# A change to a kernel

A Trainium2 kernel in raw Bass. Each change is traced through the code before it is run; then its result is given, and at the end why.

## The inputs

From the reference program:

~~~python
D_MODEL = 1024
BATCH = 1
SEQ = 512
DEPTH = 2
DEC_BATCH = 1
DEC_SEQ = 2048
PAST_LEN = 128
H_A = 6
HEAD_A = 64
A_W = H_A * HEAD_A
LORA_W = 64
LORA_A = 64
DECAY_SCALE = math.exp(-0.5)
H_B = 6
D_NOPE = 64
D_ROPE = 32
D_QK = D_NOPE + D_ROPE
D_V = 64
B_W = H_B * D_V
Q_RANK = 192
KV_RANK = 128
ROPE_THETA = 10000.0
Q_BLOCK = 128
C_GROUPS = 4
C_W = 256
C_GW = C_W // C_GROUPS
CHUNK = 128
D_MIX = A_W + B_W + C_W
CONV_W = 3
A_CONV_COLS = 3 * A_W + 2 * LORA_W + 2 * LORA_A
IN_COLS = A_CONV_COLS + A_W + Q_RANK + KV_RANK + D_ROPE + B_W + 3 * C_W
NORM_EPS = 1e-6
GN_EPS = 64e-5
kernel_name = "hybrid_rwkv7_mla_gmlp_encoder"
_drawn_inputs = setup_inputs
def setup_inputs(seed: int = 0) -> dict:
    key = jax.random.key(seed)
    ks = jax.random.split(key, 32)
    n = lambda i, shape: jax.random.normal(ks[i], shape, jnp.float32)
    D = D_MODEL
    conv_base = jnp.array([0.25, 1.0, 0.25], jnp.float32)[None, :, None]
    return {
        'x_prompt': n(0, (BATCH, SEQ, D)),
        'x_sample': n(1, (DEC_BATCH, DEC_SEQ, D)),
        'c_prompt': n(2, (BATCH, D)),
        'c_sample': n(3, (DEC_BATCH, D)),
        'norm_w': 1.0 + 0.02 * n(4, (DEPTH, D)),
        'ada_w': n(5, (DEPTH, D, 3 * D)) * (0.5 * D ** -0.5),
        'ada_b': 0.1 * n(6, (DEPTH, 3 * D)),
        'w_in': n(7, (DEPTH, D, IN_COLS)) * D ** -0.5,
        'conv_a': conv_base + 0.1 * n(8, (DEPTH, CONV_W, A_CONV_COLS)),
        'decay_w0': 0.5 * n(9, (DEPTH, 2, A_W)),
        'decay_up': n(10, (DEPTH, 2, LORA_W, A_W)) * (0.5 * LORA_W ** -0.5),
        'iclr_a0': 0.5 * n(11, (DEPTH, 2, A_W)),
        'iclr_up': n(12, (DEPTH, 2, LORA_A, A_W)) * (0.5 * LORA_A ** -0.5),
        'k_k': 0.85 + 0.05 * n(13, (DEPTH, A_W)),
        'k_a': 1.0 + 0.05 * n(14, (DEPTH, A_W)),
        'r_k': 0.1 * n(15, (DEPTH, H_A, HEAD_A)),
        'gn_w': 1.0 + 0.02 * n(16, (DEPTH, A_W)),
        'gn_b': 0.02 * n(17, (DEPTH, A_W)),
        'q_norm_w': 1.0 + 0.02 * n(18, (DEPTH, Q_RANK)),
        'w_uq': n(19, (DEPTH, Q_RANK, H_B * D_QK)) * Q_RANK ** -0.5,
        'kv_norm_w': 1.0 + 0.02 * n(20, (DEPTH, KV_RANK)),
        'w_ukv': n(21, (DEPTH, KV_RANK, H_B * (D_NOPE + D_V))) * KV_RANK ** -0.5,
        'qk_q_norm_w': 1.0 + 0.02 * n(22, (DEPTH, D_QK)),
        'qk_k_norm_w': 1.0 + 0.02 * n(23, (DEPTH, D_QK)),
        'sgu_ln_w': 1.0 + 0.02 * n(24, (DEPTH, C_W)),
        'sgu_ln_b': 0.02 * n(25, (DEPTH, C_W)),
        'w_s': n(26, (DEPTH, C_GROUPS, CHUNK, CHUNK)) * (0.5 * CHUNK ** -0.5),
        'b_s': 1.0 + 0.1 * n(27, (DEPTH, C_GROUPS, CHUNK)),
        'w_out': n(28, (DEPTH, D_MIX, D)) * D_MIX ** -0.5,
    }
def setup_inputs(seed=0):
    import zlib
    import numpy as np
    out = dict(_drawn_inputs(seed))
    spreads = {}
    factors = {'norm_w': 3.784,
     'decay_up': 3.206,
     'k_k': 200.0,
     'k_a': 3.819,
     'gn_w': 187.608,
     'gn_b': 190.743,
     'q_norm_w': 26.461,
     'w_uq': 3.477,
     'kv_norm_w': 29.683,
     'qk_q_norm_w': 29.965,
     'qk_k_norm_w': 27.729,
     'sgu_ln_w': 52.528,
     'sgu_ln_b': 48.112,
     'b_s': 12.842}
    for name, (base, spread) in spreads.items():
        noise = np.random.default_rng([zlib.crc32(name.encode()), seed]).standard_normal(out[name].shape)
        drawn = base * np.exp(spread * noise) if base else spread * noise
        out[name] = __import__('jax').numpy.asarray(drawn.astype(out[name].dtype))
    for name, factor in factors.items():
        out[name] = (out[name] * factor).astype(out[name].dtype)
    return out
~~~

## The kernel

This version passes the check below. Parts that the changes do not touch are left out, as marked.

~~~python
import itertools
import math
from contextlib import ExitStack, contextmanager
import numpy as np
import concourse.bass as bass
from concourse import mybir
F32 = mybir.dt.float32
ALU = mybir.AluOpType
ACT = mybir.ActivationFunctionType
AX = mybir.AxisListType
P = 128
D = 1024
KD = D // P
T0, T1 = 512, 2048
T = T0 + T1
G = 512
NG = T // G
TPG = G // P
NT = T // P
LAYERS = 2
HA, DH = 6, 64
BA = HA * DH // P
CH = 64
NCONV = 11
NFB = NCONV + BA
WF = NFB * P
DECAY = math.exp(-0.5)
HB, DQK, DN, DR, DV = 6, 96, 64, 32, 64
QR, KVR = 192, 128
CW, CG, CGW = 256, 4, 64
Z_CQ, Z_CKV, Z_KR, Z_GB, Z_U, Z_V, Z_GC, WT = 0, 192, 320, 352, 736, 992, 1248, 1504
LEVELS = (2, 4, 8, 16, 32)
C_NORM, C_ADAB, C_CONV, C_W0, C_A0, C_KK, C_KA, C_RK, C_GNW, C_GNB, C_QN, C_KVN, C_BS, C_ALL = np.cumsum(
    [0, 8, 16, 33, 6, 6, 3, 3, 3, 3, 3, 2, 1, 4]).tolist()
R_GATE, R_QKW, R_LNW, R_LNB, R_ALL = np.cumsum([0, 1024, 12 * DQK, CW, CW]).tolist()
# ... lines 36 to 55 stand in the diff
def stage(nc, names):
    with ExitStack() as ctx:
        sems = [ctx.enter_context(nc.semaphore(f"{n}_{next(STAGES)}")) for n in names.split()]
        with nc.Block() as block:
            yield (block, *sems)
        for s in sems:
            nc.sync.sem_clear(s)
        nc.all_engine_barrier()
class Chain:
    def __init__(self, eng, sem):
        self.eng, self.sem, self.n = eng, sem, 0
# ... lines 67 to 70 left out
    def wait(self, n=None):
        self.eng.wait_ge(self.sem, self.n if n is None else n)
def build(nc, d):
    ctx = ExitStack()
    with ctx:
        def sb(name, shape, c=ctx):
            return c.enter_context(nc.sbuf_tensor(name, shape, F32))
        ps = ctx.enter_context(nc.psum_tensor("ps", [P, 8, 512], F32))
        kc = sb("kc", [P, K_ALL])
        col = sb("col", [P, C_ALL])
        amod = sb("amod", [P, NG, 2, KD])
        eps = sb("eps", [P, 4])
        ident = kc[:, K_ID:K_ID + P]
        sems = dict(nc=nc, d=d, ps=ps, kc=kc, col=col, amod=amod, eps=eps, ident=ident)
        zero = sb("zero", [P, NFB, 2])
        with stage(nc, "copied loaded constant") as (block, copied, loaded, setd):
            @block.sync
            def _(sp):
                sp.dma_start(kc[:, :], d["consts"]).then_inc(loaded, 16)
                sp.dma_start(d["xs"], d["x"]).then_inc(copied, 16)
                sp.wait_ge(loaded, 16)
                sp.wait_ge(setd, 3)
                for c in (0, T + 2):
                    sp.dma_start(d["zf"].rearrange("(m p) t -> p m t", p=P)[:, :, c:c + 2], zero[:, :, :]).then_inc(copied, 16)
                sp.wait_ge(copied, 48)
            @block.vector
            def _(v):
                v.memset(zero[:, :, :], 0.0).then_inc(setd, 1)
                v.memset(eps[:, 0:3], -0.5).then_inc(setd, 1)
# ... lines 100 to 107 stand in the diff
            out_projection(l, **sems)
        with stage(nc, "copied") as (block, copied):
            @block.sync
            def _(sp):
                sp.dma_start(d["out"], d["xs"]).then_inc(copied, 16)
                sp.wait_ge(copied, 16)
def modulation(l, nc, d, ps, kc, col, amod, eps, ident):
    with ExitStack() as ctx:
        ada = ctx.enter_context(nc.sbuf_tensor("mod_ada", [P, KD, 3 * D], F32))
        ct = ctx.enter_context(nc.sbuf_tensor("mod_ct", [P, KD, 2], F32))
# ... lines 118 to 121 left out
        with stage(nc, "arrived silu modulated gates sent chain") as (
                block, arrived, silu, modulated, gates, sent, chain):
            @block.sync
            def _(sp):
                sp.dma_start(ct[:, :, :], d["c"]).then_inc(arrived, 16)
                sp.dma_start(col[:, :], d["cols"][bass.ds(l * P, P), :]).then_inc(arrived, 16)
                sp.dma_start(gb[:, :], d["rows"][bass.ds(l, 1), R_GATE:R_GATE + D].to_broadcast([2, D])).then_inc(arrived, 16)
                for h in range(2):
                    sp.dma_start(ada[:, 4 * h:4 * h + 4, :],
                                 d["ada_w"][:, bass.ds(l * KD + 4 * h, 4), :]).then_inc(arrived, 16)
                sp.wait_ge(gates, 2)
                for g in range(NG):
                    s = min(g, 1)
                    sp.dma_start(d["gate"][g:g + 1, :], gr[s:s + 1, :]).then_inc(sent, 16)
                sp.wait_ge(sent, 16 * NG)
            @block.scalar
            def _(a):
                a.wait_ge(arrived, 16 * 5)
                a.activation(sg[:, :, :], ct[:, :, :], ACT.Silu).then_inc(silu, 1)
            @block.tensor
            def _(pe):
# ... lines 143 to 147 left out
                last.then_inc(modulated, 1)
# ... lines 149 to 153 left out
                last.then_inc(modulated, 1)
            @block.vector
            def _(v):
                ch = Chain(v, chain)
                v.wait_ge(modulated, 1)
                v.wait_ge(arrived, 16 * 5)
                ch.link(v.tensor_tensor(mc[:, :, :], ps[:, 0, 0:32].rearrange("p (m s) -> p m s", s=2),
                                        col[:, C_ADAB:C_ADAB + 16].unsqueeze(2).to_broadcast([P, 16, 2]), ALU.add))
                ch.wait()
                for g in range(NG):
                    s = min(g, 1)
                    v.tensor_copy(amod[:, g, 1, :], mc[:, 0:8, s])
                    v.scalar_tensor_tensor(amod[:, g, 0, :], mc[:, 8:16, s], 1.0, col[:, C_NORM:C_NORM + 8],
                                           ALU.add, ALU.mult)
                v.wait_ge(modulated, 2)
# ... lines 169 to 278 stand in the diff
        dup = sb("dup", [P, 2, BA * P])
        halo = sb("halo", [P, 2])
        km = sb("km", [P, BA])
        rkb = sb("rkb", [P, BA, P])
        kk = sb("kk", [P, BA, G])
        tmp = sb("tmp", [P, BA, G])
        sg = sb("sg", [P, BA, G])
# ... lines 286 to 294 stand in the diff
            uses.add(("bonus", m), "dve")
        for e in range(2):
            for m in range(BA):
                uses.add(("w", e, m), "act")
            for m in range(BA):
                uses.add(("a", e, m), "act")
        with stage(nc, "up chain") as (block, up, chain):
            @block.sync
# ... lines 303 to 309 stand in the diff
                for m in range(BA):
# ... lines 311 to 352 stand in the diff
                            a.wait_ge(filled, uses.ready(("w", e, m)))
                            a.activation(sg[:, m, :], ps[:, uses.bank(("w", e, m)), :], ACT.Sigmoid,
                                         bias=col[:, C_W0 + e * BA + m:C_W0 + e * BA + m + 1]).then_inc(act_out, 1)
                        for m in range(BA):
# ... lines 357 to 390 stand in the diff
                    v.tensor_copy(halo[:, :], kc[:, K_HALO:K_HALO + 2 * NG].rearrange("p (g s) -> p g s", s=2)[:, bass.ds(g, 1), :].rearrange("p g s -> p (g s)")).then_inc(chain, 1)
                    ch.n += 1
                    v.wait_ge(z_in, 32)
                    ch.wait()
                    v.tensor_scalar(zc[:, :, 0:1], zc[:, :, 0:1], halo[:, 0:1], None, ALU.mult).then_inc(first, 1)
                    v.tensor_scalar(zc[:, :, G + 1:G + 2], zc[:, :, G + 1:G + 2], halo[:, 1:2], None, ALU.mult).then_inc(first, 1)
                    order = (9, 10, 3, 4, 5, 0, 1, 2, 6, 7, 8)
                    for n, m in enumerate(order):
                        v.wait_ge(first, 3 + n)
                        ch.link(v.scalar_tensor_tensor(cv[:, m, :], zc[:, m, 1:G + 1], col[:, C_CONV + NCONV + m:C_CONV + NCONV + m + 1],
                                                       cv[:, m, :], ALU.mult, ALU.add))
                        ch.wait()
                        v.scalar_tensor_tensor(cv[:, m, :], zc[:, m, 2:G + 2],
                                               col[:, C_CONV + 2 * NCONV + m:C_CONV + 2 * NCONV + m + 1],
                                               cv[:, m, :], ALU.mult, ALU.add).then_inc(conv, 1)
                    v.wait_ge(conv, 11)
                    r, k, val = cv[:, 0:3, :], cv[:, 3:6, :], cv[:, 6:9, :]
                    for m in range(BA):
                        last = v.tensor_scalar(kk[:, m, :], cv[:, 3 + m, :], col[:, C_KK + m:C_KK + m + 1], None, ALU.mult)
                        ch.link(last)
                    ch.wait()
                    v.tensor_tensor(zc[:, 3:6, 0:G], r, k, ALU.mult).then_inc(keys, 1)
# ... lines 413 to 431 stand in the diff
                            if e:
                                o, i = ip[:, m, ::-1], sg[:, m, ::-1]
                            last = v.tensor_tensor_scan(o, rst, i, 0.0, ALU.mult, ALU.add)
                        last.then_inc(decayed, 1)
# ... lines 436 to 441 stand in the diff
                        end = CH if e == 0 else 0
                        ch.link(v.tensor_copy(pe_[:, :, :], pw[:, :, :, end:end + 1].rearrange("p m c t -> p m (c t)")))
                        v.wait_ge(act_out, uses.emptied(("a", e, BA - 1))[1])
                        ch.link(v.tensor_tensor(tmp[:, :, :], aa[:, :, :], kk[:, :, :], ALU.mult))
                        ch.wait()
                        v.wait_ge(inverse, 2 + 2 * e)
                        ch.link(v.tensor_tensor(sc[:, :, 2, :], tmp[:, :, :], ip[:, :, :], ALU.mult))
                        for m in range(BA):
                            ch.link(v.tensor_scalar(aa[:, m, :], aa[:, m, :], col[:, C_KA + m:C_KA + m + 1], km[:, m:m + 1], ALU.mult, ALU.add))
# ... lines 451 to 453 left out
                        v.tensor_tensor(sc[:, :, 3, :], aa[:, :, :], ip[:, :, :], ALU.mult).then_inc(scaled_out, 1)
                        if e == 0:
                            v.wait_ge(gated, 1)
# ... lines 457 to 459 left out
                            last.then_inc(gated, 1)
def rwkv_scan(l, nc, d, ps, kc, col, amod, eps, ident):
    HD = HA // 2
    with ExitStack() as ctx:
        def sb(name, shape):
            return ctx.enter_context(nc.sbuf_tensor("scan_" + name, shape, F32))
# ... lines 466 to 482 left out
        uses = Uses()
# ... lines 484 to 518 left out
            def _(v):
                for e in range(2):
                    for c in range(2):
                        v.memset(S[e][c][:, :, :], 0.0).then_inc(zeroed, 1)
        with nc.Fori(0, NT) as i:
            with stage(nc, "in0 in1 filled act_out dve_out inverse0 pend_m masked kept sent chain") as (
                    block, in0, in1, filled, act_out, dve_out, inverse0, pend_m, masked, kept, sent, chain):
                arrived = (in0, in1)
                emptied = {"act": act_out, "dve": dve_out}
                tile = lambda e: i if e == 0 else NT - 1 - i
                def wait_for(eng, label):
                    name, n = uses.emptied(label)
                    eng.wait_ge(emptied[name], n)
                @block.sync
                def _(sp):
                    for e in range(2):
                        for m in range(BA):
                            sp.dma_start(src[e][:, m, :, :], d["sc"][(e * BA + m) * P:(e * BA + m + 1) * P, :, bass.ds(tile(e) * P, P)]).then_inc(arrived[e], 16)
                        sp.dma_start(vf[e][:, :, :], d["sv"][:, bass.ds(tile(e) * P, P)].rearrange("(m p) t -> p m t", p=P)).then_inc(arrived[e], 16)
                        sp.dma_start(pend[e][:, :, :], d["pe"][e * BA * P:(e + 1) * BA * P, bass.ds(tile(e) * 2, 2)].rearrange("(m p) t -> p m t", p=P)).then_inc(arrived[e], 16)
                    for e in range(2):
                        wait_for(sp, ("O", e))
                        sp.dma_start(d["oa"][bass.ds(tile(e) * P + e * T, P), :], out[e][:, :]).then_inc(sent, 16)
                    sp.wait_ge(sent, 32)
# ... lines 543 to 754 left out
def mla_prepare(l, nc, d, ps, kc, col, amod, eps, ident):
    NH2 = 2 * HB
    with ExitStack() as ctx:
        def sb(name, shape):
            return ctx.enter_context(nc.sbuf_tensor("mla_" + name, shape, F32))
# ... lines 760 to 764 left out
        ss = sb("ss", [P, 2, TPG, 2])
        cT = [sb(f"cT{j}", [P, 3, P]) for j in range(TPG)]
        qk = [sb(f"qk{j}", [P, NH2, DQK]) for j in range(TPG)]
        sq = [sb(f"sq{j}", [P, NH2, DQK]) for j in range(TPG)]
# ... lines 769 to 772 left out
        uses = Uses()
# ... lines 774 to 783 left out
            def _(sp):
                sp.dma_start(wuq[:, :, :], d["w_uq"][:, bass.ds(l * 2, 2), :]).then_inc(loaded, 16)
                sp.dma_start(wkv[:, :], d["w_ukv"][bass.ds(l * P, P), :]).then_inc(loaded, 16)
                sp.dma_start(wn[:, :, :].rearrange("p h f -> p (h f)"),
                             d["rows"][bass.ds(l, 1), R_QKW:R_QKW + NH2 * DQK].to_broadcast([P, NH2 * DQK])).then_inc(loaded, 16)
                sp.wait_ge(loaded, 48)
            @block.vector
            def _(v):
                for j in range(TPG):
                    v.memset(cT[j][:, :, :], 0.0).then_inc(zeroed, 1)
                    v.memset(va[j][:, :, :], 1.0).then_inc(zeroed, 1)
        with nc.Fori(0, NG) as g:
            with stage(nc, "z_in sq rs scaled filled act_out dve_out ropek squared summed rsn chain rotated sent") as (
                    block, z_in, sqd, rs, scaled, filled, act_out, dve_out, ropek, squared, summed, rsn, chain, rotated, sent):
                emptied = {"act": act_out, "dve": dve_out}
# ... lines 799 to 802 left out
                def _(sp):
                    sp.dma_start(zb[:, :, :], d["zt"][bass.ds(g * G, G), 0:Z_GB].rearrange("(j p) n -> p j n", p=P)).then_inc(z_in, 16)
                    sp.dma_start(rope[:, :, :], d["rope"][bass.ds(g * G, G), :].rearrange("(j p) n -> p j n", p=P)).then_inc(z_in, 16)
                    for j in range(TPG):
                        wait_for(sp, ("qkv", j, 3))
                        sp.dma_start(d["va"][bass.ds(g * G + j * P, P), :], va[j][:, :, :].rearrange("p h c -> p (h c)")).then_inc(sent, 16)
                    for j in range(TPG):
                        wait_for(sp, ("t", j, 0))
                        wait_for(sp, ("t", j, 2))
                        sp.dma_start(d["qkt"].rearrange("(h f) t -> f h t", f=DQK)[:, :, bass.ds(g * G + j * P, P)], qT[j][:, :, :]).then_inc(sent, 16)
                    sp.wait_ge(sent, 16 * 2 * TPG)
                @block.scalar
                def _(a):
                    a.wait_ge(z_in, 32)
                    for j in range(TPG):
                        squares = sq[j][:, :, :].rearrange("p h f -> p (h f)")
# ... lines 819 to 921 left out
def mla_attention(l, nc, d, ps, kc, col, amod, eps, ident):
    NS, NPB, LAG = 4, 4, 2
    seqs = [(0, T0), (T0, T1)]
    with ExitStack() as ctx:
        def sb(name, shape):
            return ctx.enter_context(nc.sbuf_tensor("att_" + name, shape, F32))
# ... lines 928 to 936 left out
        uses = Uses()
        rows = []
        for first, n in seqs:
# ... lines 940 to 950 left out
            def _(v):
                v.memset(K[DQK:DQK + 1, :], 1.0).then_inc(ones, 1)
        with nc.Fori(0, HB) as h:
            with stage(nc, "arrived filled act_out dve_out maxed scores exps values o_out turned rec_s normed sent") as (
                    block, arrived, filled, act_out, dve_out, maxed, scores, exps, values, o_out, turned, rec_s, normed, sent):
                emptied = {"act": act_out, "dve": dve_out}
                @block.sync
                def _(sp):
                    sp.dma_start(Q[0:DQK, :], d["qkt"][bass.ds(h * DQK, DQK), :]).then_inc(arrived, 16)
                    sp.dma_start(K[0:DQK, :], d["qkt"][bass.ds(h * DQK + HB * DQK, DQK), :]).then_inc(arrived, 16)
                    sp.dma_start(V[:, :, :], d["va"].rearrange("(n p) c -> p n c", p=P)[:, :, bass.ds(h * (DV + 1), DV + 1)]).then_inc(arrived, 16)
                    sp.wait_ge(normed, NG)
                    sp.dma_start(d["ob"].rearrange("(n p) c -> p n c", p=P)[:, :, bass.ds(h * DV, DV)], out[:, :, :]).then_inc(sent, 16)
                    sp.wait_ge(sent, 16)
                @block.tensor
                def _(pe):
# ... lines 967 to 988 left out
                    for n in range(len(blocks) + LAG):
# ... lines 990 to 994 left out
                        if n >= LAG:
                            g, kb = blocks[n - LAG]
                            pe.wait_ge(exps, n - LAG + 1)
                            first = n - LAG == 0 or blocks[n - LAG - 1][0] != g
# ... lines 999 to 1006 left out
                def _(a):
                    for g in range(NG):
                        u = ("row", g)
                        a.wait_ge(filled, uses.ready(u))
                        a.activation(Q[DQK:DQK + 1, g * G:(g + 1) * G], ps[DQK:DQK + 1, uses.bank(u), :], ACT.Copy, scale=-1.0).then_inc(act_out, 1)
                    for n in range(len(blocks)):
                        a.wait_ge(scores, n + 1)
                        if n >= NPB:
                            a.wait_ge(values, n - NPB + 1)
                        a.activation(pr[:, n % NPB, :], ps[:, n % NS, :], ACT.Exp, scale=DQK ** -0.5).then_inc(exps, 1)
                @block.vector
                def _(v):
                    for t, c, k0 in rows:
                        u = ("m", t, c)
                        v.wait_ge(filled, uses.ready(u))
                        dst = mx[:, t:t + 1] if t < T0 // P else part[:, t, c:c + 1]
# ... lines 1023 to 1039 left out
def out_projection(l, nc, d, ps, kc, col, amod, eps, ident):
# ... lines 1041 to 1043 left out
    with ExitStack() as ctx:
        def sb(name, shape):
            return ctx.enter_context(nc.sbuf_tensor("fin_" + name, shape, F32))
# ... lines 1047 to 1049 left out
        gate = sb("gate", [P, D])
        gn = sb("gn", [P, BA, G])
        bn = sb("bn", [P, BA, G])
# ... lines 1053 to 1059 left out
        st = sb("st", [P, TPG, 8])
        sm = sb("sm", [P, TPG, 3, HA])
        rv = sb("rv", [P, 2, TPG])
        uses = Uses()
# ... lines 1064 to 1074 left out
            def _(sp):
                sp.dma_start(wo[:, :, :], d["w_out"][:, bass.ds(l * KD, KD), :]).then_inc(loaded, 16)
                sp.dma_start(ws[:, :, :], d["w_s"][bass.ds(l * P, P), :].rearrange("p (g n) -> p g n", g=CG)).then_inc(loaded, 16)
                sp.dma_start(ln[:, :, :].rearrange("p a n -> p (a n)"), d["rows"][bass.ds(l, 1), R_LNW:R_LNW + 2 * CW].to_broadcast([P, 2 * CW])).then_inc(loaded, 16)
                sp.wait_ge(loaded, 48)
        with nc.Fori(0, NG) as g:
            with stage(nc, "in0 in1 in2 in3 gates silu yb_s filled act_out dve_out stats rsv lnd yc_s mean cent squared vars rsn ya_s chain sent") as (
# ... lines 1082 to 1084 left out
                emptied = {"act": act_out, "dve": dve_out}
# ... lines 1086 to 1131 left out
                def _(v):
# ... lines 1133 to 1179 left out
                    for j in R4:
                        for c in range(2):
                            u = ("p", j, c)
                            w = slice(512 * c, 512 * (c + 1))
                            v.wait_ge(filled, uses.ready(u))
                            v.tensor_tensor(tmp[:, c, 0:512], ps[:, uses.bank(u), :], gate[:, w], ALU.mult).then_inc(dve_out, 1)
# ... lines 1186 to 1188 left out
                def _(pe):
                    def bank_free(u):
                        f = uses.former(u)
                        if f:
                            pe.wait_ge(emptied[f[0]], f[1])
# ... lines 1194 to 1223 left out
def shape_constants():
# ... lines 1225 to 1229 left out
    first = (a // 2 == b // 2)
# ... lines 1231 to 1252 left out
def kernel(**i):
# ... lines 1254 to 1263 left out
    col = np.concatenate([cols(a["norm_w"]), cols(a["ada_b"][:, 0:2 * D]), cols(a["conv_a"]), cols(a["decay_w0"]),
# ... lines 1265 to 1269 left out
    arrays = {
        "x": np.concatenate([a["x_prompt"][0], a["x_sample"][0]], axis=0),
        "c": np.stack([a["c_prompt"][0], a["c_sample"][0]]).reshape(2, KD, P).transpose(2, 1, 0),
        "consts": consts, "rope": rope, "cols": col.reshape(L * P, C_ALL), "rows": rows,
        "ada_w": a["ada_w"].reshape(L * KD, P, 3 * D), "w_f": w_f.reshape(L * KD, P, WF),
        "w_t": a["w_in"][:, :, WF:].reshape(L * KD, P, WT), "w_out": a["w_out"].reshape(L * KD, P, D),
# ... lines 1276 to 1278 left out
    }
    arrays = {n: np.ascontiguousarray(v) for n, v in arrays.items()}
    nc = _bacc.Bacc("TRN2", target_bir_lowering=False, num_devices=1)
# ... lines 1282 to 1288 stand in the diff
        d[n] = nc.dram_tensor("s_" + n, shape, F32, kind="Internal").ap()
    d["out"] = nc.dram_tensor("out", (T, D), F32, kind="ExternalOutput").ap()
    build(nc, d)
    r = _run(nc, [{"in_" + n: v for n, v in arrays.items()}], core_ids=[0])
    y = r.results[0]["out"]
    return y[None, 0:T0], y[None, T0:]
~~~

## The check

Each version is built for the chip and then run in the instruction-level simulator with its race detector on. The run must end, and the outputs must be finite and agree with the reference within bounds. A version can fail by a data race, a semaphore race, a deadlock, NaN or inf, wrong values, a read of memory that it has not written, or a refusal by the build. The simulator fills memory that was never written with NaN and refuses most reads of bytes that still belong to an earlier tile.

## Change 1, to the kernel above

~~~diff
--- before.py
+++ after.py
@@ -36,20 +36,20 @@
 K_ID, K_BD, K_MA, K_MX, K_MXT, K_LV, K_RST, K_KEEP, K_HALO, K_ALL = np.cumsum(
     [0, 128, 128, 1024, 256, 256, 640, 512, 40, 10]).tolist()
 class Uses:
-    def __init__(self):
-        self.order, self.at, self.n = [], {}, {"act": 0, "dve": 0}
+    def __init__(self, banks=8, base=0):
+        self.order, self.at, self.n, self.banks, self.base = [], {}, {"act": 0, "dve": 0}, banks, base
     def add(self, label, engine):
         self.n[engine] += 1
         self.at[label] = len(self.order)
         self.order.append((engine, self.n[engine]))
     def bank(self, label):
-        return self.at[label] % 8
+        return self.base + self.at[label] % self.banks
     def ready(self, label):
         return self.at[label] + 1
     def emptied(self, label):
         return self.order[self.at[label]]
     def former(self, label):
-        n = self.at[label] - 8
+        n = self.at[label] - self.banks
         return self.order[n] if n >= 0 else None
 STAGES = itertools.count()
 @contextmanager
@@ -100,8 +100,8 @@
                 v.memset(eps[:, 3:4], 1.0).then_inc(setd, 1)
         with nc.Fori(0, LAYERS) as l:
             modulation(l, **sems)
-            in_projection(l, **sems)
-            rwkv_prepare(l, **sems)
+            feature_projection(l, **sems)
+            token_projection(l, **sems)
             rwkv_scan(l, **sems)
             mla_prepare(l, **sems)
             mla_attention(l, **sems)
@@ -169,110 +169,102 @@
                 for j in range(2):
                     v.tensor_tensor(gr[:, 512 * j:512 * (j + 1)], ps[0:2, 1 + j, :],
                                     gb[:, 512 * j:512 * (j + 1)], ALU.add).then_inc(gates, 1)
-def in_projection(l, nc, d, ps, kc, col, amod, eps, ident):
+def feature_projection(l, nc, d, ps, kc, col, amod, eps, ident):
     with ExitStack() as ctx:
-        wf = ctx.enter_context(nc.sbuf_tensor("proj_wf", [P, KD, WF], F32))
-        wt = ctx.enter_context(nc.sbuf_tensor("proj_wt", [P, KD, WT], F32))
-        xt = ctx.enter_context(nc.sbuf_tensor("proj_xt", [P, TPG, D], F32))
-        hT = ctx.enter_context(nc.sbuf_tensor("proj_hT", [P, KD, G], F32))
+        def sb(name, shape):
+            return ctx.enter_context(nc.sbuf_tensor("feat_" + name, shape, F32))
         NB = 6
-        st = ctx.enter_context(nc.sbuf_tensor("proj_st", [P, NB, 512], F32))
-        cur = ctx.enter_context(nc.sbuf_tensor("proj_cur", [P, 2, KD], F32))
-        ss = ctx.enter_context(nc.sbuf_tensor("proj_ss", [P, 3, TPG], F32))
+        wf = sb("wf", [P, KD, WF])
+        x = sb("x", [P, TPG, D])
+        hT = sb("hT", [P, KD, G])
+        st = sb("st", [P, NB, G])
+        cur = sb("cur", [P, 2, KD])
+        ss = sb("ss", [P, 3, TPG])
         with stage(nc, "weights") as (block, weights):
             @block.sync
             def _(sp):
                 sp.dma_start(wf[:, :, :], d["w_f"][:, bass.ds(l * KD, KD), :]).then_inc(weights, 16)
-                sp.wait_ge(weights, 32)
-            @block.scalar
-            def _(a):
-                a.dma_start(wt[:, :, :], d["w_t"][:, bass.ds(l * KD, KD), :]).then_inc(weights, 16)
+                sp.wait_ge(weights, 16)
         uses = Uses()
         for k in range(KD):
             uses.add(("h", k), "dve")
-        outs = [("f", m, 0, G) for m in range(NFB)]
-        outs += [("t", j, c, min(c + 512, WT)) for j in range(TPG) for c in range(0, WT, 512)]
-        for n, o in enumerate(outs):
-            uses.add(o, "act" if n % 2 else "dve")
+        for m in range(NFB):
+            uses.add(("f", m), "act" if m % 2 else "dve")
         with nc.Fori(0, NG) as g:
-            with stage(nc, "x_in sq rs scaled filled act_out dve_out modv s0 s1 s2 s3 s4 s5") as (
-                    block, x_in, sq, rs, scaled, filled, act_out, dve_out, modv, *sent):
+            with stage(nc, "x_in square_sums roots scaled filled act_out dve_out modulated kept s0 s1 s2 s3 s4 s5") as (
+                    block, x_in, square_sums, roots, scaled, filled, act_out, dve_out, modulated, kept, *sent):
                 out_of = {"act": act_out, "dve": dve_out}
                 @block.sync
                 def _(sp):
-                    sp.dma_start(xt[:, :, :], d["xs"][bass.ds(g * G, G), :].rearrange("(j p) n -> p j n", p=P)).then_inc(x_in, 16)
-                    for n, o in enumerate(outs):
-                        eng, c = uses.emptied(o)
+                    sp.dma_start(x[:, :, :], d["xs"][bass.ds(g * G, G), :].rearrange("(j p) n -> p j n", p=P)).then_inc(x_in, 16)
+                    sp.wait_ge(dve_out, KD)
+                    sp.dma_start(d["ht"][:, bass.ds(g * G, G)].rearrange("(k p) t -> p k t", p=P), hT[:, :, :]).then_inc(kept, 16)
+                    for m in range(NFB):
+                        eng, c = uses.emptied(("f", m))
                         sp.wait_ge(out_of[eng], c)
-                        kind, m, a, b = o
-                        dst = (d["zf"][m * P:(m + 1) * P, bass.ds(g * G + 2, G)] if kind == "f"
-                               else d["zt"][bass.ds(g * G + m * P, P), a:b])
-                        sp.dma_start(dst, st[:, n % NB, 0:b - a]).then_inc(sent[n % NB], 16)
+                        sp.dma_start(d["zf"][m * P:(m + 1) * P, bass.ds(g * G + 2, G)], st[:, m % NB, :]).then_inc(sent[m % NB], 16)
+                    sp.wait_ge(kept, 16)
                     for i in range(NB):
-                        sp.wait_ge(sent[i], 16 * len(range(i, len(outs), NB)))
+                        sp.wait_ge(sent[i], 16 * len(range(i, NFB, NB)))
                 @block.scalar
                 def _(a):
                     a.wait_ge(x_in, 16)
                     for j in range(TPG):
-                        a.activation(hT[:, 2 * j:2 * j + 2, :], xt[:, j, :].rearrange("p (a n) -> p a n", a=2), ACT.Square,
-                                     accum_out=ss[:, 0, j:j + 1]).then_inc(sq, 1)
-                    for n, o in enumerate(outs):
-                        if uses.emptied(o)[0] == "act":
-                            if n >= NB:
-                                a.wait_ge(sent[n % NB], 16 * (n // NB))
-                            a.wait_ge(filled, uses.ready(o))
-                            w = o[3] - o[2]
-                            a.activation(st[:, n % NB, 0:w], ps[:, uses.bank(o), 0:w], ACT.Copy).then_inc(act_out, 1)
+                        a.activation(hT[:, 2 * j:2 * j + 2, :], x[:, j, :].rearrange("p (a n) -> p a n", a=2), ACT.Square,
+                                     accum_out=ss[:, 0, j:j + 1]).then_inc(square_sums, 1)
+                    for m in range(1, NFB, 2):
+                        if m >= NB:
+                            a.wait_ge(sent[m % NB], 16 * (m // NB))
+                        a.wait_ge(filled, uses.ready(("f", m)))
+                        a.activation(st[:, m % NB, :], ps[:, uses.bank(("f", m)), :], ACT.Copy).then_inc(act_out, 1)
                 @block.gpsimd
                 def _(p):
-                    p.wait_ge(sq, TPG)
-                    p.tensor_scalar(ss[:, 1, :], ss[:, 0, :], 1.0 / D, 1e-6, ALU.mult, ALU.add).then_inc(rs, 1)
-                    p.wait_ge(rs, 1)
-                    p.tensor_tensor(ss[:, 2, :], ss[:, 1, :], eps[:, 0:1].to_broadcast([P, TPG]), ALU.pow).then_inc(rs, 1)
+                    p.wait_ge(square_sums, TPG)
+                    p.tensor_scalar(ss[:, 1, :], ss[:, 0, :], 1.0 / D, 1e-6, ALU.mult, ALU.add).then_inc(roots, 1)
+                    p.wait_ge(roots, 1)
+                    p.tensor_tensor(ss[:, 2, :], ss[:, 1, :], eps[:, 0:1].to_broadcast([P, TPG]), ALU.pow).then_inc(roots, 1)
                 @block.vector
                 def _(v):
-                    v.tensor_copy(cur[:, :, :], amod[:, bass.ds(g, 1), :, :].rearrange("p g a k -> p (g a) k")).then_inc(modv, 1)
-                    v.wait_ge(rs, 2)
-                    for j in range(TPG):
-                        v.tensor_scalar(xt[:, j, :], xt[:, j, :], ss[:, 2, j:j + 1], None, ALU.mult).then_inc(scaled, 1)
-                    v.wait_ge(modv, 1)
+                    v.tensor_copy(cur[:, :, :], amod[:, bass.ds(g, 1), :, :].rearrange("p g a k -> p (g a) k")).then_inc(modulated, 1)
+                    v.wait_ge(roots, 2)
+                    for j in range(TPG):
+                        v.tensor_scalar(x[:, j, :], x[:, j, :], ss[:, 2, j:j + 1], None, ALU.mult).then_inc(scaled, 1)
+                    v.wait_ge(modulated, 1)
                     for k in range(KD):
                         v.wait_ge(filled, uses.ready(("h", k)))
                         v.tensor_scalar(hT[:, k, :], ps[:, uses.bank(("h", k)), :], cur[:, 0, k:k + 1],
                                         cur[:, 1, k:k + 1], ALU.mult, ALU.add).then_inc(dve_out, 1)
-                    for n, o in enumerate(outs):
-                        if uses.emptied(o)[0] == "dve":
-                            if n >= NB:
-                                v.wait_ge(sent[n % NB], 16 * (n // NB))
-                            v.wait_ge(filled, uses.ready(o))
-                            w = o[3] - o[2]
-                            v.tensor_copy(st[:, n % NB, 0:w], ps[:, uses.bank(o), 0:w]).then_inc(dve_out, 1)
+                    for m in range(0, NFB, 2):
+                        if m >= NB:
+                            v.wait_ge(sent[m % NB], 16 * (m // NB))
+                        v.wait_ge(filled, uses.ready(("f", m)))
+                        v.tensor_copy(st[:, m % NB, :], ps[:, uses.bank(("f", m)), :]).then_inc(dve_out, 1)
                 @block.tensor
                 def _(pe):
                     pe.wait_ge(scaled, TPG)
                     for k in range(KD):
                         for j in range(TPG):
                             last = pe.transpose(ps[:, uses.bank(("h", k)), j * P:(j + 1) * P],
-                                                xt[:, j, k * P:(k + 1) * P], ident)
+                                                x[:, j, k * P:(k + 1) * P], ident)
                         last.then_inc(filled, 1)
                     pe.wait_ge(dve_out, KD)
-                    for o in outs:
-                        eng, c = uses.former(o)
+                    for m in range(NFB):
+                        u = ("f", m)
+                        eng, c = uses.former(u)
                         pe.wait_ge(out_of[eng], c)
-                        kind, m, a, b = o
                         for k in range(KD):
-                            if kind == "f":
-                                last = pe.matmul(ps[:, uses.bank(o), :], wf[:, k, m * P:(m + 1) * P], hT[:, k, :],
-                                                 start=(k == 0), stop=(k == KD - 1))
-                            else:
-                                last = pe.matmul(ps[:, uses.bank(o), 0:b - a], hT[:, k, m * P:(m + 1) * P],
-                                                 wt[:, k, a:b], start=(k == 0), stop=(k == KD - 1))
+                            last = pe.matmul(ps[:, uses.bank(u), :], wf[:, k, m * P:(m + 1) * P], hT[:, k, :],
+                                             start=(k == 0), stop=(k == KD - 1))
                         last.then_inc(filled, 1)
-def rwkv_prepare(l, nc, d, ps, kc, col, amod, eps, ident):
+def token_projection(l, nc, d, ps, kc, col, amod, eps, ident):
     with ExitStack() as ctx:
         def sb(name, shape):
             return ctx.enter_context(nc.sbuf_tensor("prep_" + name, shape, F32))
         NC8 = G // CH
+        NB = 3
+        wt = sb("wt", [P, KD, WT])
+        hT = sb("hT", [P, KD, G])
+        st = sb("st", [P, NB, 512])
         zc = sb("zc", [P, NCONV, G + 2])
         cv = sb("cv", [P, NCONV, G])
         ga = sb("ga", [P, BA, G])
@@ -286,9 +278,13 @@
         aa = sb("aa", [P, BA, G])
         pw = sb("pw", [P, BA, NC8, CH + 1])
         ip = sb("ip", [P, BA, G])
-        scs = [sb(f"sc{e}", [P, BA, 4, G]) for e in range(2)]
+        sc = sb("sc", [P, BA, 4, G])
         pes = [sb(f"pe{e}", [P, BA, NC8]) for e in range(2)]
-        uses = Uses()
+        tiles = Uses(4, 0)
+        pieces = [(j, c, min(c + 512, WT)) for j in range(TPG) for c in range(0, WT, 512)]
+        for u in pieces:
+            tiles.add(u, "act")
+        uses = Uses(4, 4)
         for m in range(BA):
             uses.add(("kk", m), "act")
         for m in range(BA):
@@ -303,7 +299,8 @@
             def _(sp):
                 sp.dma_start(dup[:, 0, :], d["decay_up"][bass.ds(l * P, P), :]).then_inc(up, 16)
                 sp.dma_start(dup[:, 1, :], d["iclr_up"][bass.ds(l * P, P), :]).then_inc(up, 16)
-                sp.wait_ge(up, 32)
+                sp.dma_start(wt[:, :, :], d["w_t"][:, bass.ds(l * KD, KD), :]).then_inc(up, 16)
+                sp.wait_ge(up, 48)
             @block.vector
             def _(v):
                 v.tensor_scalar(km[:, :], col[:, C_KA:C_KA + BA], -1.0, 1.0, ALU.mult, ALU.add).then_inc(chain, 1)
@@ -311,42 +308,64 @@
                     v.tensor_scalar(rkb[:, m, :], kc[:, K_BD:K_BD + P], col[:, C_RK + m:C_RK + m + 1], None,
                                     ALU.mult).then_inc(chain, 1)
         with nc.Fori(0, NG) as g:
-            with stage(nc, "z_in first conv lora squares filled act_out dve_out keys scaled_out decayed inverse sent  chain gated") as (
-                    block, z_in, first, conv, lora, squares, filled, act_out, dve_out, keys, scaled_out, decayed, inverse, sent,
+            with stage(nc, "h_in z_filled z_out s0 s1 s2 dir_sent z_in first conv lora_in squares filled act_out dve_out keys scaled_out decayed inverse sent  chain gated") as (
+                    block, h_in, z_filled, z_out, s0, s1, s2, dir_sent, z_in, first, conv, lora_in, squares, filled, act_out, dve_out, keys, scaled_out, decayed, inverse, sent,
                     chain, gated):
+                piece_sent = (s0, s1, s2)
                 @block.sync
                 def _(sp):
                     sp.dma_start(zc[:, :, :], d["zf"][0:NCONV * P, bass.ds(g * G + 1, G + 2)].rearrange("(m p) t -> p m t", p=P)).then_inc(z_in, 16)
+                    sp.dma_start(hT[:, :, :], d["ht"][:, bass.ds(g * G, G)].rearrange("(k p) t -> p k t", p=P)).then_inc(h_in, 16)
                     sp.dma_start(ga[:, :, :], d["zf"][NCONV * P:NFB * P, bass.ds(g * G + 2, G)].rearrange("(m p) t -> p m t", p=P)).then_inc(z_in, 16)
-                    sp.wait_ge(conv, NCONV)
-                    sp.dma_start(d["sv"][:, bass.ds(g * G, G)].rearrange("(m p) t -> p m t", p=P), cv[:, 6:9, :]).then_inc(sent, 16)
-                    sp.wait_ge(gated, 2)
-                    sp.dma_start(d["gn"][:, bass.ds(g * G, G)].rearrange("(m p) t -> p m t", p=P), ga[:, :, :]).then_inc(sent, 16)
-                    sp.dma_start(d["bn"][:, bass.ds(g * G, G)].rearrange("(m p) t -> p m t", p=P), zc[:, 8:11, 0:G]).then_inc(sent, 16)
+                    for n, (j, c0, c1) in enumerate(pieces):
+                        sp.wait_ge(z_out, n + 1)
+                        sp.dma_start(d["zt"][bass.ds(g * G + j * P, P), c0:c1], st[:, n % NB, 0:c1 - c0]).then_inc(piece_sent[n % NB], 16)
+                    for i in range(NB):
+                        sp.wait_ge(piece_sent[i], 16 * len(range(i, len(pieces), NB)))
+                    sp.wait_ge(sent, 16 * 3)
+                    sp.wait_ge(dir_sent, 16 * 8)
+                @block.gpsimd
+                def _(p):
+                    p.wait_ge(conv, NCONV)
+                    p.dma_start(d["sv"][:, bass.ds(g * G, G)].rearrange("(m p) t -> p m t", p=P), cv[:, 6:9, :]).then_inc(sent, 16)
                     for e in range(2):
-                        sp.wait_ge(scaled_out, e + 1)
+                        p.wait_ge(scaled_out, e + 1)
                         for m in range(BA):
-                            sp.dma_start(d["sc"][(e * BA + m) * P:(e * BA + m + 1) * P, :, bass.ds(g * G, G)],
-                                         scs[e][:, m, :, :]).then_inc(sent, 16)
-                        sp.dma_start(d["pe"][e * BA * P:(e + 1) * BA * P, bass.ds(g * NC8, NC8)].rearrange("(m p) t -> p m t", p=P),
-                                     pes[e][:, :, :]).then_inc(sent, 16)
-                    sp.wait_ge(sent, 16 * 11)
+                            p.dma_start(d["sc"][(e * BA + m) * P:(e * BA + m + 1) * P, :, bass.ds(g * G, G)],
+                                        sc[:, m, :, :]).then_inc(dir_sent, 16)
+                        p.dma_start(d["pe"][e * BA * P:(e + 1) * BA * P, bass.ds(g * NC8, NC8)].rearrange("(m p) t -> p m t", p=P),
+                                    pes[e][:, :, :]).then_inc(dir_sent, 16)
+                        if e == 0:
+                            p.wait_ge(gated, 2)
+                            p.dma_start(d["gn"][:, bass.ds(g * G, G)].rearrange("(m p) t -> p m t", p=P), ga[:, :, :]).then_inc(sent, 16)
+                            p.dma_start(d["bn"][:, bass.ds(g * G, G)].rearrange("(m p) t -> p m t", p=P), zc[:, 8:11, 0:G]).then_inc(sent, 16)
                 @block.scalar
                 def _(a):
+                    def empty(n0, n1):
+                        for n in range(n0, n1):
+                            j, c0, c1 = pieces[n]
+                            if n >= NB:
+                                a.wait_ge(piece_sent[n % NB], 16 * (n // NB))
+                            a.wait_ge(z_filled, n + 1)
+                            a.activation(st[:, n % NB, 0:c1 - c0], ps[:, tiles.bank(pieces[n]), 0:c1 - c0], ACT.Copy).then_inc(z_out, 1)
                     a.wait_ge(z_in, 32)
                     a.wait_ge(first, 2)
                     for m in (9, 10, 3, 4, 5, 0, 1, 2, 6, 7, 8):
                         a.activation(cv[:, m, :], zc[:, m, 0:G], ACT.Copy,
                                      scale=col[:, C_CONV + m:C_CONV + m + 1]).then_inc(first, 1)
                     a.wait_ge(conv, 1)
-                    a.activation(cv[:, 9, :], cv[:, 9, :], ACT.Tanh).then_inc(lora, 1)
+                    a.activation(cv[:, 9, :], cv[:, 9, :], ACT.Tanh).then_inc(lora_in, 1)
                     a.wait_ge(keys, 1)
                     a.activation(tmp[:, :, :], kk[:, :, :], ACT.Square).then_inc(squares, 1)
+                    empty(0, 3)
                     for m in range(BA):
                         a.wait_ge(filled, uses.ready(("kk", m)))
                         a.activation(tmp[:, m, :], ps[:, uses.bank(("kk", m)), :], ACT.Sqrt).then_inc(act_out, 1)
+                    empty(3, 4)
+                    a.activation(zc[:, 0:3, 0:G], ga[:, :, :], ACT.Silu).then_inc(gated, 1)
                     for e in range(2):
                         if e:
+                            empty(6, 9)
                             a.wait_ge(decayed, 1)
                             a.wait_ge(scaled_out, 1)
                         for m in range(BA):
@@ -357,34 +376,56 @@
                             a.wait_ge(filled, uses.ready(("a", e, m)))
                             a.activation(aa[:, m, :], ps[:, uses.bank(("a", e, m)), :], ACT.Sigmoid,
                                          bias=col[:, C_A0 + e * BA + m:C_A0 + e * BA + m + 1]).then_inc(act_out, 1)
+                        empty(*((4, 6) if e == 0 else (9, 11)))
                         a.wait_ge(decayed, 1 + e)
                         at = 1 if e == 0 else 0
                         a.activation(pw[:, :, :, at:at + CH], ip[:, :, :].rearrange("p m (c t) -> p m c t", t=CH), ACT.Exp,
                                      scale=-DECAY).then_inc(inverse, 1)
                         a.activation(ip[:, :, :], ip[:, :, :], ACT.Exp, scale=DECAY).then_inc(inverse, 1)
-                        if e == 0:
-                            a.activation(zc[:, 0:3, 0:G], ga[:, :, :], ACT.Silu).then_inc(gated, 1)
+                    empty(11, len(pieces))
                 @block.tensor
                 def _(pe):
+                    def project(n0, n1):
+                        for n in range(n0, n1):
+                            j, c0, c1 = pieces[n]
+                            if n >= 4:
+                                pe.wait_ge(z_out, n - 3)
+                            for k in range(KD):
+                                last = pe.matmul(ps[:, tiles.bank(pieces[n]), 0:c1 - c0], hT[:, k, j * P:(j + 1) * P], wt[:, k, c0:c1],
+                                                 start=(k == 0), stop=(k == KD - 1))
+                            last.then_inc(z_filled, 1)
+                    def lora(kind, e):
+                        n = "wa".index(kind)
+                        for m in range(BA):
+                            u = (kind, e, m)
+                            f = uses.former(u)
+                            pe.wait_ge(act_out if f[0] == "act" else dve_out, f[1])
+                            pe.matmul(ps[:, uses.bank(u), :], dup[DH * e:DH * e + DH, n, m * P:(m + 1) * P],
+                                      cv[DH * e:DH * e + DH, 9 + n, :], start=True, stop=True).then_inc(filled, 1)
+                    pe.wait_ge(h_in, 16)
+                    project(0, 3)
                     pe.wait_ge(squares, 1)
                     for m in range(BA):
                         pe.matmul(ps[:, uses.bank(("kk", m)), :], kc[:, K_BD:K_BD + P], tmp[:, m, :],
                                   start=True, stop=True).then_inc(filled, 1)
-                    pe.wait_ge(keys, 1)
+                    project(3, 4)
                     for m in range(BA):
                         u = ("bonus", m)
+                        f = uses.former(u)
+                        if f:
+                            pe.wait_ge(act_out, f[1])
                         pe.matmul(ps[:, uses.bank(u), :], rkb[:, m, :], zc[:, 3 + m, 0:G], start=True, stop=True).then_inc(filled, 1)
-                    pe.wait_ge(lora, 1)
+                    project(4, 5)
+                    pe.wait_ge(lora_in, 1)
                     pe.wait_ge(conv, 2)
-                    for e in range(2):
-                        for n, kind in enumerate("wa"):
-                            for m in range(BA):
-                                u = (kind, e, m)
-                                f = uses.former(u)
-                                if f:
-                                    pe.wait_ge(act_out if f[0] == "act" else dve_out, f[1])
-                                pe.matmul(ps[:, uses.bank(u), :], dup[DH * e:DH * e + DH, n, m * P:(m + 1) * P],
-                                          cv[DH * e:DH * e + DH, 9 + n, :], start=True, stop=True).then_inc(filled, 1)
+                    lora("w", 0)
+                    project(5, 6)
+                    lora("a", 0)
+                    project(6, 10)
+                    lora("w", 1)
+                    project(10, 11)
+                    lora("a", 1)
+                    project(11, len(pieces))
                 @block.vector
                 def _(v):
                     ch = Chain(v, chain)
@@ -413,19 +454,19 @@
                     for m in range(BA):
                         v.wait_ge(act_out, m + 1)
                         ch.link(v.tensor_scalar(tmp[:, m, :], tmp[:, m, :], 1e-12, None, ALU.max))
+                    for m in range(BA):
+                        v.wait_ge(filled, uses.ready(("bonus", m)))
+                        v.tensor_tensor(zc[:, 8 + m, 0:G], ps[:, uses.bank(("bonus", m)), :], cv[:, 6 + m, :], ALU.mult).then_inc(dve_out, 1)
                     ch.wait()
                     ch.link(v.reciprocal(tmp[:, :, :], tmp[:, :, :]))
                     ch.wait()
                     ch.link(v.tensor_tensor(kk[:, :, :], kk[:, :, :], tmp[:, :, :], ALU.mult))
-                    for m in range(BA):
-                        v.wait_ge(filled, uses.ready(("bonus", m)))
-                        v.tensor_tensor(zc[:, 8 + m, 0:G], ps[:, uses.bank(("bonus", m)), :], cv[:, 6 + m, :], ALU.mult).then_inc(dve_out, 1)
                     rst = kc[:, K_RST:K_RST + G]
                     for e in range(2):
                         at, before = (1, 0) if e == 0 else (0, 1)
                         one = 0 if e == 0 else CH
                         v.wait_ge(act_out, uses.emptied(("w", e, BA - 1))[1])
-                        sc, pe_ = scs[e], pes[e]
+                        pe_ = pes[e]
                         v.memset(pw[:, :, :, one:one + 1], 1.0)
                         for m in range(BA):
                             o, i = ip[:, m, :], sg[:, m, :]
@@ -436,6 +477,8 @@
                         v.wait_ge(inverse, 1 + 2 * e)
                         now = pw[:, :, :, at:at + CH]
                         prev = pw[:, :, :, before:before + CH]
+                        if e:
+                            v.wait_ge(dir_sent, 16 * 4)
                         c4 = lambda x: x.rearrange("p m (c t) -> p m c t", t=CH)
                         ch.link(v.tensor_tensor(c4(sc[:, :, 1, :]), c4(r), now, ALU.mult))
                         ch.link(v.tensor_tensor(c4(sc[:, :, 0, :]), c4(kk[:, :, :]), prev, ALU.mult))
@@ -1282,7 +1325,7 @@
     d = {n: nc.dram_tensor("in_" + n, v.shape, F32, kind="ExternalInput").ap() for n, v in arrays.items()}
     for n in ("ada_w", "w_f", "w_t", "w_out", "w_uq"):
         d[n] = d[n].rearrange("k p n -> p k n")
-    scratch = {"xs": (T, D), "gate": (NG, D), "zf": (NFB * P, T + 4), "zt": (T, WT), "sc": (2 * BA * P, 4, T), "sv": (BA * P, T),
+    scratch = {"xs": (T, D), "gate": (NG, D), "zf": (NFB * P, T + 4), "zt": (T, WT), "ht": (D, T), "sc": (2 * BA * P, 4, T), "sv": (BA * P, T),
                "pe": (2 * BA * P, T // CH), "gn": (BA * P, T), "bn": (BA * P, T), "oa": (2 * T, HA * DH), "ob": (T, HB * DV),
                "qkt": (2 * HB * DQK, T), "va": (T, HB * (DV + 1))}
     for n, shape in scratch.items():
~~~

### Trace

1. The diff, hunk by hunk.
   - `Uses` gains `banks` and `base`, with defaults 8 and 0.
   - The layer loop calls `feature_projection` and `token_projection`.
   - `feature_projection` keeps `wf`, `x`, `hT`, six `st` slots and the f outputs. It adds a DMA of `hT` to `d["ht"]` on `kept`.
   - `token_projection` is the old RWKV preparation plus `wt`, `hT` and a 3-slot `st`. It has one `sc` instead of two, `tiles` on banks 0-3 and `uses` on banks 4-7.
   - The load stage reads `wt` on `up`, now waiting for 48.
   - The group stage adds `h_in z_filled z_out s0 s1 s2 dir_sent`. Result DMAs move to the GpSimd queue, piece DMAs go on sync, and `empty` and `project` are interleaved. Silu moves earlier and `wait_ge(keys, 1)` leaves TensorE.
   - Vector computes bonus before the reciprocal, `sc` is shared, and `wait_ge(dir_sent, 64)` is added for e=1.
   - Scratch `ht` is (1024, 2560).

2. Names and unpacking. The token stage string has 22 words and the unpack has 22 names in the same order. The feature string has 9 names plus s0..s5, and `*sent` takes six. `lora` is now a local function and its semaphore is `lora_in`; ScalarE and TensorE both use the new name. `sc` is no longer assigned inside the vector function, so it resolves to the outer tensor.

3. Space in `token_projection`, bytes per partition.
   - wt 48128, hT 16384, st 6144, zc 22616, cv 22528, ga 6144, dup 3072, halo and km 20, rkb 1536.
   - kk, tmp, sg and aa 24576, pw 6240, ip 6144, sc 24576, pes 192.
   - The sum is 188300. Globals are kc 11976, col 364, amod 320, eps 16 and zero 112, which is 12788.
   - The total is 201088 against about 212992 usable (the Trainium skill's SBUF page gives roughly 208 KiB after the descriptor scratch). It fits with 11904 to spare. The feature stage drops `wt` and is smaller than before.

4. Feature banks and slots. h k takes index k and bank k; f m takes index 8+m and bank m%8. f0 has former h0 (dve 1). f8 has former f0 (dve 9), f9 former f1 (act 1), f13 former f5 (act 3). ScalarE runs m=1,3..13 and Vector 0,2..12, in agreement with `m % 2`. Slot m%6 has the parity of m, so each slot has one writer. m=6 waits `sent[0]` for 16, and m=13 waits `sent[1]` for 32, after DMAs 1 and 7. Final counts are 48,48,32,32,32,32, matching 14 DMAs.

5. Can the new `ht` DMA read `hT` early or late? `sp.wait_ge(dve_out, KD)` needs 8, and Vector's first eight increments are the `hT` writes. Nothing overwrites `hT` until the next trip's Square. `sp.wait_ge(kept, 16)` and the stage barrier precede that trip. All of `ht` is written over five groups before `token_projection` reads it with the same `(k p) t` layout. `pe.wait_ge(h_in, 16)` guards the SBUF copy.

6. Token pieces: 4 x 3 = 12, the last width of each row being 480. TensorE's ranges are 0-3, 3-4, 4-5, 5-6, 6-10, 10-11, 11-12. ScalarE's are 0-3, 3-4, 4-6, 6-9, 9-11, 11-12. Both cover every piece once, in order. Piece 4 in bank 0 waits z_out 1, piece 7 waits 4, and piece 11 in bank 3 waits 8, when piece 7 has been emptied. `st`: n=3 waits s0 at 16, and n=11 waits s2 at 48 after DMAs 2, 5, 8. One DMA is in flight per slot semaphore. The end wait is 64 on each.

7. `uses` on banks 4-7.
   - kk: 4,5,6. bonus: 7,4,5. w0: 6,7,4. a0: 5,6,7. w1: 4,5,6. a1: 7,4,5.
   - Formers: bonus0 none, bonus1 act 1, bonus2 act 2.
   - w0: act 3, dve 1, dve 2. a0: dve 3, act 4, act 5.
   - w1: act 6, 7, 8. a1: act 9, 10, 11.
   - TensorE issues in index order, so `filled` equals `ready`. For bonus, `pe.wait_ge(act_out, f[1])` is right since its formers are kk. `lora` never meets a None former, its lowest index being 6. No bank is shared with `tiles`.

8. Is there a cycle among TensorE, ScalarE and Vector?
   - TensorE does pieces 0-2 with no z_out wait, then waits squares. ScalarE posts squares before emptying anything.
   - kk needs only squares. ScalarE empties 0-2, does Sqrt, and then empties 3, which TensorE filled after kk.
   - Piece 4 needs z_out 1. w0 needs act 3 and dve 2; Vector gets there from act_out 3 and filled bonus.
   - Piece 5 needs z_out 2. a0 needs dve 3 and act 5.
   - Pieces 6-9 need z_out 3,4,5,6. `empty(4, 6)` comes after the a0 sigmoids and needs z_filled 6, already met.
   - For e=1, `empty(6, 9)` needs z_filled 9 and TensorE needs at most z_out 5 for it. w1 needs act 8. Piece 10 needs z_out 7, a1 needs act 11, `empty(9, 11)` needs z_filled 11, and piece 11 needs z_out 8. Every wait has an earlier supplier.

9. Does GpSimd's order block Vector? It waits conv 11, then scaled_out 1, issues four direction DMAs, and waits gated 2. Vector posts that second gated in e=0 with no dependence on DMAs. Vector's e=1 wait for dir_sent 64 is met by those four DMAs. Only then can scaled_out reach 2 and the next four be issued, so 64 cannot be mixed with later increments. The wait stands before the first `sc` write of e=1. `pes[e]` stays double.

10. Removed `pe.wait_ge(keys, 1)`: bonus reads `zc[:, 3 + m, 0:G]`, written by the keys instruction. TensorE has passed `squares`, which ScalarE posts after `a.wait_ge(keys, 1)`. The order survives through that chain.

11. Earlier Silu into `zc[:, 0:3, 0:G]`: could Vector's convolution still be reading rows 0-2? Keys is issued after `v.wait_ge(conv, 11)`, and ScalarE waited for keys, so those reads are finished. `ga` arrived with z_in 32. The consumer's lines 457 to 459 are unseen, behind the printed `v.wait_ge(gated, 1)`.

12. Bonus moved before the reciprocal. It writes zc rows 8-10, whose convolution reads ended at conv 11. `ch.wait()` still stands between the max writes of `tmp` and the reciprocal. The `kk` multiply is now followed by the scans. Its reader, `sc[:, :, 0, :]`, comes after `v.wait_ge(inverse, 1)`, which ScalarE posts only after `decayed` from a later Vector instruction. Vector's queue is strict FIFO with a drain per operation, so the multiply has landed.
    The `bn` DMA needs bonus complete: dve 3 gates a0, and Vector waits act_out 9 before scaled_out and gated.

13. Endings: gpsimd issues sv, gn and bn (48 on `sent`) and 8 direction DMAs (128). Sync waits for both before the clears. These are plain fp32 copies between SBUF and DRAM, legal from GpSimd. The `up` stage has three DMAs for 48.

14. Weighing. No printed line shows a fault, and the arithmetic is the same fp32 work in another order. The riskiest new access is the e=1 overwrite of the shared `sc` while its e=0 DMAs read it, closed by `v.wait_ge(dir_sent, 16 * 4)`. Next is bank reuse in the 4-bank ring, closed by the former waits of step 7. The forecast is a pass.

Verdict before the run: it passes the check (chance of passing: 91 in 100).

### Result

The version failed with a semaphore race.

~~~text
SemaphoreRace: Pool (I-1393) drains, which waits for semaphore $146 sent_46 to reach 96, the software DGE's count for the DMAs it queued on it, but the semaphore is at 48 after being decremented or cleared without a dma_reset: on hardware Pool is still waiting (dma_reset the semaphore before clearing it).
~~~

## Trying a fix

The message says Pool's drain waits for `sent_46` to reach 96, the software DGE's count, while the semaphore stands at 48. In `token_projection` the new `@block.gpsimd` queues `sv`, `gn` and `bn` on `sent`: 48 a trip. `stage` ends each trip with `nc.sync.sem_clear(s)`, so after two trips the software count is 96 and the semaphore only 48. Step 13 checked only one trip's totals. `dir_sent` carries the same slip: 128 after two trips against 256. The move to `p.dma_start` set it off. A repair can be a dma_reset before each clear, or issue through a hardware queue. No printed line resets a DMA queue, so sync is chosen; on ScalarE the waits for Vector would sit among its activations.

~~~diff
--- before.py
+++ after.py
@@ -318,26 +318,26 @@
                     sp.dma_start(hT[:, :, :], d["ht"][:, bass.ds(g * G, G)].rearrange("(k p) t -> p k t", p=P)).then_inc(h_in, 16)
                     sp.dma_start(ga[:, :, :], d["zf"][NCONV * P:NFB * P, bass.ds(g * G + 2, G)].rearrange("(m p) t -> p m t", p=P)).then_inc(z_in, 16)
+                    sp.wait_ge(conv, NCONV)
+                    sp.dma_start(d["sv"][:, bass.ds(g * G, G)].rearrange("(m p) t -> p m t", p=P), cv[:, 6:9, :]).then_inc(sent, 16)
+                    def send_direction(e):
+                        sp.wait_ge(scaled_out, e + 1)
+                        for m in range(BA):
+                            sp.dma_start(d["sc"][(e * BA + m) * P:(e * BA + m + 1) * P, :, bass.ds(g * G, G)],
+                                         sc[:, m, :, :]).then_inc(dir_sent, 16)
+                        sp.dma_start(d["pe"][e * BA * P:(e + 1) * BA * P, bass.ds(g * NC8, NC8)].rearrange("(m p) t -> p m t", p=P),
+                                     pes[e][:, :, :]).then_inc(dir_sent, 16)
                     for n, (j, c0, c1) in enumerate(pieces):
                         sp.wait_ge(z_out, n + 1)
                         sp.dma_start(d["zt"][bass.ds(g * G + j * P, P), c0:c1], st[:, n % NB, 0:c1 - c0]).then_inc(piece_sent[n % NB], 16)
+                        if n == 8:
+                            send_direction(0)
+                            sp.wait_ge(gated, 2)
+                            sp.dma_start(d["gn"][:, bass.ds(g * G, G)].rearrange("(m p) t -> p m t", p=P), ga[:, :, :]).then_inc(sent, 16)
+                            sp.dma_start(d["bn"][:, bass.ds(g * G, G)].rearrange("(m p) t -> p m t", p=P), zc[:, 8:11, 0:G]).then_inc(sent, 16)
+                    send_direction(1)
                     for i in range(NB):
                         sp.wait_ge(piece_sent[i], 16 * len(range(i, len(pieces), NB)))
                     sp.wait_ge(sent, 16 * 3)
                     sp.wait_ge(dir_sent, 16 * 8)
-                @block.gpsimd
-                def _(p):
-                    p.wait_ge(conv, NCONV)
-                    p.dma_start(d["sv"][:, bass.ds(g * G, G)].rearrange("(m p) t -> p m t", p=P), cv[:, 6:9, :]).then_inc(sent, 16)
-                    for e in range(2):
-                        p.wait_ge(scaled_out, e + 1)
-                        for m in range(BA):
-                            p.dma_start(d["sc"][(e * BA + m) * P:(e * BA + m + 1) * P, :, bass.ds(g * G, G)],
-                                        sc[:, m, :, :]).then_inc(dir_sent, 16)
-                        p.dma_start(d["pe"][e * BA * P:(e + 1) * BA * P, bass.ds(g * NC8, NC8)].rearrange("(m p) t -> p m t", p=P),
-                                    pes[e][:, :, :]).then_inc(dir_sent, 16)
-                        if e == 0:
-                            p.wait_ge(gated, 2)
-                            p.dma_start(d["gn"][:, bass.ds(g * G, G)].rearrange("(m p) t -> p m t", p=P), ga[:, :, :]).then_inc(sent, 16)
-                            p.dma_start(d["bn"][:, bass.ds(g * G, G)].rearrange("(m p) t -> p m t", p=P), zc[:, 8:11, 0:G]).then_inc(sent, 16)
                 @block.scalar
                 def _(a):
~~~

No software-DGE DMA is left on `sent` or `dir_sent`, so clearing them leaves no stale count. The new risk is a deadlock in sync's single queue. `conv` precedes `z_out`; `empty(6, 9)` precedes ScalarE's wait for `scaled_out`; the e=0 results need no piece after 8; `empty(9, 11)` needs pieces 6 and 7, already sent; piece 11 precedes the e=1 results. Totals stay 48 and 128 and SBUF is unchanged. A fault hidden in later trips remains possible. Chance of passing: 88 in 100.

The patched version passed the check.

The run confirms that issuing the eleven result DMAs from sync removes the stale count, and that sync's merged order ends without deadlock in the simulator; the patched version was not run on a chip. It is a cure. It gives up the separate GpSimd result queue: the e=0 results now wait for `z_out` 9, and the e=1 results for `z_out` 12. The rest of the change stays. No other printed stage issues DMAs from GpSimd.

## Why change 1 failed

The deciding rule comes from the checker's message: the software DGE keeps a count of the DMAs queued on a semaphore, and clearing the semaphore without a `dma_reset` does not lower that count. The Trainium skill's DMA page asks for a dedicated semaphore that is 0 at first DMA use.

Before the change the same results left through `sp.dma_start`, a hardware queue, so the bare `sem_clear` in `stage` left no software count behind. The message speaks of hardware still waiting; no chip run is shown.

The trace in hindsight. Step 13 went wrong in its inference. Its statements that the copies are "legal from GpSimd" and that "Sync waits for both before the clears" are true, but it assumes that a completed wait makes the clear harmless whichever engine issued the DMAs. Step 14's "No printed line shows a fault" and its pass forecast rest on that assumption, and its list of risks omits the clear. Step 9 checked only the order within one trip. Its phrase "with no dependence on DMAs" is also too wide: Vector's `v.wait_ge(gated, 1)` needs Silu, which ScalarE issues after `empty(3, 4)` has waited for piece 0's DMA on sync. That DMA needs nothing from GpSimd, so the step's finding that GpSimd does not block Vector within the trip holds. No step carried the moved semaphores into the second trip.

The printed code shows the conditions: `p.dma_start(...).then_inc(sent, 16)` inside `nc.Fori(0, NG)`, and `stage` clearing with a bare `sem_clear`. The printed stages of the kernel before the change issue their DMAs from sync, and one from scalar. Foreseeing the failure also needed the checker's rule about `dma_reset`.

Step 12 has a weak reason too. It takes Vector's drain as proof that the `kk` multiply has landed, but the Trainium skill's VectorE page says the drain does not make a same-engine read after write safe. What supports the order is the memset and scans between the multiply and its reader, with the `decayed` and `inverse` waits.

The recounted space, bank and former numbers hold.

To carry over. Where DMAs are issued from the GpSimd queue, follow each of their semaphores through the clear and into the next loop trip. A software-DGE semaphore cleared or decremented without a `dma_reset` leaves a later Pool drain waiting for the accumulated count once more DMAs are queued on it.
